# A change to a kernel

A Trainium2 kernel in raw Bass. Each change is traced through the code before it is run; then its result is given, and at the end why.

## The inputs

From the reference program:

~~~python
D_MODEL = 1024
BATCH = 1
SEQ = 256
DEPTH = 2
DEC_BATCH = 8
DEC_SEQ = 8
PAST_LEN = 2048
PAGE_SIZE = 128
HEAD_DIM = 64
ROT_DIM = HEAD_DIM // 4
ROPE_THETA = 500000.0
DIL_PAIRS = ((128, 1), (512, 4), (2048, 16))
N_GROUPS_A = 3
HEADS_PER_GROUP_A = 4
A_OUT = HEADS_PER_GROUP_A * HEAD_DIM
N_HEADS_B = 8
N_KV_B = 2
GQA_B = N_HEADS_B // N_KV_B
WINDOW_B = 128
B_Q = N_HEADS_B * HEAD_DIM
B_KV = N_KV_B * HEAD_DIM
IN_COLS = N_GROUPS_A * 3 * A_OUT + B_Q + 2 * B_KV + 2 * D_MODEL
D_FF = ((8 * D_MODEL // 3 + 127) // 128) * 128
BLK = 128
NORM_EPS = 1e-6
NEG = -1e30
SCALE = HEAD_DIM ** -0.5
kernel_name = "hybrid_dilated_sinkgqa_macaron_decode_step"
_drawn_inputs = setup_inputs
def setup_inputs(seed: int = 0) -> dict:
    key = jax.random.key(seed)
    ks = iter(jax.random.split(key, 24))
    f32 = jnp.float32
    def nrm(shape, scale):
        return jax.random.normal(next(ks), shape, f32) * scale
    def gain(shape):
        return 1.0 + 0.05 * jax.random.normal(next(ks), shape, f32)
    inp = {}
    inp["x_prompt"] = nrm((BATCH, SEQ, D_MODEL), 1.0)
    inp["x_sample"] = nrm((DEC_BATCH, DEC_SEQ, D_MODEL), 1.0)
    inp["cache_a1"] = nrm((DEPTH, DEC_BATCH, min(DIL_PAIRS[0][0], PAST_LEN), 2, HEADS_PER_GROUP_A, HEAD_DIM), 1.0)
    inp["cache_a2"] = nrm((DEPTH, DEC_BATCH, min(DIL_PAIRS[1][0], PAST_LEN), 2, HEADS_PER_GROUP_A, HEAD_DIM), 1.0)
    inp["cache_a3"] = nrm((DEPTH, DEC_BATCH, min(DIL_PAIRS[2][0], PAST_LEN), 2, HEADS_PER_GROUP_A, HEAD_DIM), 1.0)
    inp["cache_b"] = nrm((DEPTH, DEC_BATCH, min(WINDOW_B, PAST_LEN), 2, N_KV_B, HEAD_DIM), 1.0)
    inp["norm_ffn1"] = gain((DEPTH, D_MODEL))
    inp["ffn1_gate"] = nrm((DEPTH, D_MODEL, D_FF), D_MODEL ** -0.5)
    inp["ffn1_up"] = nrm((DEPTH, D_MODEL, D_FF), D_MODEL ** -0.5)
    inp["ffn1_down"] = nrm((DEPTH, D_FF, D_MODEL), D_FF ** -0.5)
    inp["norm_mix"] = gain((DEPTH, D_MODEL))
    inp["w_in"] = nrm((DEPTH, D_MODEL, IN_COLS), D_MODEL ** -0.5)
    inp["sinks"] = nrm((DEPTH, N_HEADS_B), 0.5)
    inp["w_branch_a"] = nrm((DEPTH, A_OUT, D_MODEL), A_OUT ** -0.5)
    inp["w_branch_b"] = nrm((DEPTH, B_Q, D_MODEL), B_Q ** -0.5)
    inp["w_out"] = nrm((DEPTH, D_MODEL, D_MODEL), D_MODEL ** -0.5)
    inp["norm_ffn2"] = gain((DEPTH, D_MODEL))
    inp["ffn2_gate"] = nrm((DEPTH, D_MODEL, D_FF), D_MODEL ** -0.5)
    inp["ffn2_up"] = nrm((DEPTH, D_MODEL, D_FF), D_MODEL ** -0.5)
    inp["ffn2_down"] = nrm((DEPTH, D_FF, D_MODEL), D_FF ** -0.5)
    inp["norm_final"] = gain((D_MODEL,))
    return inp
def setup_inputs(seed=0):
    import zlib
    import numpy as np
    out = dict(_drawn_inputs(seed))
    spreads = {}
    factors = {'sinks': 8.0}
    for name, (base, spread) in spreads.items():
        noise = np.random.default_rng([zlib.crc32(name.encode()), seed]).standard_normal(out[name].shape)
        drawn = base * np.exp(spread * noise) if base else spread * noise
        out[name] = __import__('jax').numpy.asarray(drawn.astype(out[name].dtype))
    for name, factor in factors.items():
        out[name] = (out[name] * factor).astype(out[name].dtype)
    return out
~~~

## The kernel

This version passes the check below. Parts that the changes do not touch are left out, as marked.

~~~python
from contextlib import ExitStack
import numpy as np
import concourse.bass as bass
from concourse import mybir
F32 = mybir.dt.float32
F32R = mybir.dt.float32r
ALU = mybir.AluOpType
ACT = mybir.ActivationFunctionType
P = 128
DEPTH = 2
D = 1024
SEQ = 256
NB, NT = 8, 8
TOK = SEQ + NB * NT
HD = 64
KD = D // P
F = ((8 * D // 3 + 127) // 128) * 128
KF = F // P
DILS = ((128, 1), (512, 4), (2048, 16))
NG = len(DILS)
SCALE = HD ** -0.5
EPS = 1e-6
NEG = -1e30
HALF = 32
CT = 13
WIN = 128
UT = 8
RAW = 4
RING = 4
DN_TILES = (6, 5, 6, 5)
DN_K0 = (0, 6, 11, 17)
BR_TILES = 6
W_OUT_AHEAD = 6
N_IN = 40
U_GU = (0, 132)
U_DN = (44, 176)
U_IN, U_BR, U_WO = 76, 116, 124
NU = 208
LOADS = (("x", 0), ("a", 0), ("x", 1), ("a", 1), ("x", 2), ("b", 0), ("x", 3), ("b", 1), ("w", 2), ("w", 3))
XPARTS = 4
LOAD_AFTER = {("b", 0): 0, ("b", 1): 1, ("w", 2): 2}
YPARTS = ((0, 3), (3, 5), (5, 7), (7, 8))
HALF_UNIT = UT // 2 * P
START_RUNS = ((0, (0, 1)), (0, (2, 3)), (1, (0, 1, 2, 3)), (0, (4, 5)), (0, (6, 7)), (1, (4, 5, 6, 7)))
WARM = 14
TILE_C = 80
R_GU, R_DN = (0, 68), (44, 112)
R_BR, R_WO = 52, 60
NR = 120
COLS = [("q", _g, _c) for _c in range(2) for _g in range(NG)]
# ... lines 51 to 55 left out
KV_UNITS = [u for u, c in enumerate(COLS) if c[0] in "kv"]
K_UNITS = [u for u in KV_UNITS if COLS[u][0] == "k"]
QK_UNITS = [u for u, c in enumerate(COLS) if c[0] in "qk"]
G_UNITS = [u for u, c in enumerate(COLS) if c[0] in ("ga", "gb")]
def qk_slot(kind, g, c):
    if g == 3:
        return 0 if kind == "k" else 1 + c
    return (5 if kind == "q" else 11) + 2 * g + c
def v_slot(g, c):
    return 6 if g == 3 else 2 * g + c
ITEMS = [("A", 0, 0), ("A", 0, 1), ("A", 1, 0), ("A", 1, 1), ("SA", 0, 0), ("SA", 1, 0)]
ITEMS += [("B", _c, _t) for _c in range(2) for _t in range(2)] + [("SB", 0, 0)]
NI = len(ITEMS)
SA0 = ITEMS.index(("SA", 0, 0))
SINKED = [i for i, _i in enumerate(ITEMS) if _i[0] in ("B", "SB")]
KV_RING = 5
KST = 3
T1 = 3
QK_GATES, QK_GATE0 = 12, 5
ROWS_LATER = 3
N_KV = 4 * CT
K_FULL = (0, CT, CT + 1)
N_QM = CT + 2
BLOCKS = (((0, 0), (0, 1), (1, 0), (2, 0)), ((1, 1), (2, 1), (0, 0), (0, 1)))
NBK = 4
def tokens(parity):
    return slice(parity, SEQ, 2)
BEATS = {10: "S0", 12: "T0 S1", 15: "T1 O0 S2", 18: "T2 O1 S3", 21: "T3 O2 S4", 24: "T4 O3 S5",
         26: "T5 O4 S6", 28: "T6 O5 S7", 30: "T7 O6 S8", 32: "T8 O7 S9", 34: "T9 O8 S10", 36: "T10 O9", 38: "O10"}
TILES = {10: 4, 12: 4, 15: 5, 18: 5, 21: 4, 23: 4, 26: 4, 28: 4, 30: 5, 32: 4, 34: 4, 36: 5}
FILL_Q = 6
def mixer_steps():
    steps, tile = [], 0
    for u in range(N_IN):
        if u - ROWS_LATER in KV_UNITS:
            steps.append(("R", u - ROWS_LATER))
            INNER_ROWS[u] = u - ROWS_LATER
        steps.append(("U", u))
        low, norm = [], []
        for word in BEATS.get(u, "").split():
            i = int(word[1:])
            if word[0] == "O":
                steps.append(("O", i))
                if ITEMS[i][0] != "SA":
                    steps.append(("W", i))
                    low.append(("L", i))
            else:
                steps.append((word[0], i))
                if word[0] == "S":
                    norm.append(("N", i))
        for n in range(2):
            if ("Y", SA0 + n) in steps and ("W", SA0 + n) not in steps and "O" not in BEATS.get(u, ""):
                steps += [("X", SA0 + n), ("W", SA0 + n)]
                low.append(("L", SA0 + n))
        steps += low
        for _ in range(TILES.get(u, 0)):
            steps.append(("K" if tile < 2 * CT else "V", tile))
            tile += 1
            if tile == CT:
                steps += [("E", SA0), ("Q", 1)]
            if tile in (3 * CT, 4 * CT):
                steps.append(("Y", SA0 + tile // CT - 3))
        steps.append(("w", u))
        steps += norm
        if u == FILL_Q:
            steps.append(("Q", 0))
        if u - 1 in G_UNITS:
            steps.append(("G", u - 1))
    steps.append(("G", N_IN - 1))
    return steps
INNER_ROWS = {}
STEPS = mixer_steps()
OUT_ORDER = [n for _k, n in STEPS if _k == "W"]
S_EVENTS = [n for _k, n in STEPS if _k == "S" and ITEMS[n][0] != "SA"]
T_EVENTS = [n for _k, n in STEPS if _k == "T"]
assert len(OUT_ORDER) == NI and len([_k for _k, _n in STEPS if _k in "KV"]) == N_KV
def before(kind, step):
    return sum(k == kind for k, _ in STEPS[:STEPS.index(step)])
def cache_load_places():
    at, last = {}, 0
    for kind, n in STEPS:
        if kind == "U":
            last = n
        if kind in ("K", "V"):
            at[n] = last
    return [8 + n for n in range(KV_RING)] + [min(at[n - KV_RING] + 7, 55) for n in range(KV_RING, N_KV)]
KV_PLACE = cache_load_places()
C_COS, C_SIN = 0, TOK
C_MA = 2 * TOK
C_MB = C_MA + NG * SEQ
C_SA = C_MB + SEQ
N_SA = NG * (P + HALF)
C_SB = C_SA + N_SA
N_SB = P + HALF
C_ID = C_SB + N_SB
N_C = C_ID + P
def constants():
# ... lines 153 to 156 left out
    pos = np.concatenate([np.arange(SEQ), np.tile(2048 + np.arange(NT), NB)]).astype(np.float32)
# ... lines 158 to 178 left out
        o = C_SA + NG * P + g * HALF
        c[:, o:o + HALF] = np.where(ok, 0, NEG)
    c[:, C_SB:C_SB + P] = np.where(r > t, 0, NEG)
    c[:, C_SB + P:C_SB + N_SB] = np.where((nb == b) & (s <= t), 0, NEG)
    c[:, C_ID:C_ID + P] = np.eye(P, dtype=np.float32)
    return c
BK_KV = 2
BK_THIRD = 4
BK_ROWS = 6
BK_S = 3
BK_T = 5
BK_O = 7
BK_DN = 4
BK_WO = (5, 6, 3)
BK_BR = ((3, 4), (0, 1), (2, 7))
LATE_LOW = 6
def build(nc, a):
    ctx = ExitStack()
    with ctx:
        def sb(name, shape, dt=F32, where=ctx):
            return where.enter_context(nc.sbuf_tensor(name, shape, dt))
        def sem(name):
            return ctx.enter_context(nc.semaphore(name))
        const = sb("const", [P, N_C])
        ones = sb("ones", [P, P])
        eps = sb("eps", [P, 1])
        gains = sb("gains", [P, 3 * DEPTH + 1, KD])
        sinks = sb("sinks", [P, DEPTH, 10])
        x = sb("x", [P, KD, TOK])
        zs = sb("zs", [P, 2, TOK])
        xhi = sb("xhi", [P, KD, TOK], F32R)
# ... lines 210 to 229 left out
        gate_mem = sb("gate", [P, 2 * KD - QK_GATES, TOK])
# ... lines 231 to 259 left out
            ma = sb("ma", [P, 2, TOK], F32, out_mem)
            mb = sb("mb", [P, 2, TOK], F32, out_mem)
# ... lines 262 to 265 left out
        ps = ctx.enter_context(nc.psum_tensor("ps", [P, 8, 512], F32))
# ... lines 267 to 281 left out
        taken = sem("taken")
# ... lines 283 to 294 left out
        rinv_ready = sem("rinv_ready")
        tabs_ready = sem("tabs_ready")
        zs_done = sem("zs_done")
        t1_done = sem("t1_done")
        shuf_done = sem("shuf_done")
        shs_done = sem("shs_done")
        rope_done = sem("rope_done")
        qm_zero = sem("qm_zero")
        qm_done = sem("qm_done")
        pm_zero = sem("pm_zero")
        kvt_done = sem("kvt_done")
        kvtok_done = sem("kvtok_done")
        kst_out = [sem(f"kst_out{s}") for s in range(KST)]
        v_out = sem("v_out")
        gtanh_done = sem("gtanh_done")
        gate_ready = sem("gate_ready")
        vb_in = sem("vb_in")
        kb_in = sem("kb_in")
        kvc_in = [sem(f"kvc_in{s}") for s in range(KV_RING)]
        kvc_used = sem("kvc_used")
        qb_done = sem("qb_done")
        sts_done = sem("sts_done")
        osb_done = sem("osb_done")
        s_scores = sem("s_scores")
        s_max = sem("s_max")
        s_masked = sem("s_masked")
        s_exp = sem("s_exp")
        s_den = sem("s_den")
        s_rden = sem("s_rden")
        s_norm = sem("s_norm")
        s_pt = sem("s_pt")
# ... lines 326 to 330 left out
        mab_done = sem("mab_done")
# ... lines 332 to 338 left out
        def at(v):
            return bass.ds(v, 1)
        def plain(eng):
            eng.sem_inc(passed, 1)
        def gate(k):
            return qk[:, QK_GATE0 + k, :] if k < QK_GATES else gate_mem[:, k - QK_GATES, :]
        def unit_out(n):
            return ps[:, BK_THIRD if n == 2 else n % 2, 0:TOK]
        def segments(i):
            kind, _, t = ITEMS[i]
            return {"B": (P * (t + 1), 4), "A": (NBK * P, 2), "SB": (N_SB, 4), "SA": (N_SA, 1)}[kind]
        def segment(i, s):
            w = segments(i)[0]
            return e[:, s * w:(s + 1) * w]
        def out_place(i, o):
            kind, c, t = ITEMS[i]
            if kind == "B":
                return (o[:, 2 + 2 * c:4 + 2 * c, t * P:(t + 1) * P],
                        ps[:, BK_O, 0:2 * P].rearrange("p (c n) -> p c n", c=2))
            if kind == "A":
                return o[:, c, tokens(t)], ps[:, BK_O, 0:P]
            return (o[:, 2:6, SEQ:TOK].rearrange("p c (b n) -> p b c n", b=NB),
                    ps[:, BK_O, 0:2 * P].rearrange("p (b c n) -> p b c n", b=NB, c=4))
        def out_halves(half, hh, o):
            r = slice(HD * hh, HD * (hh + 1))
            s0 = SEQ + HALF * half
            src = ps[r, BK_O, 0:2 * (P + 2 * NT)].rearrange("p (c n) -> p c n", c=2)[:, :, 0:P]
            src = src.rearrange("p c (b x) -> p c b x", b=4)[:, :, :, NT * hh:NT * (hh + 1)]
            return o[r, 0:2, s0:s0 + HALF].rearrange("p c (b n) -> p c b n", b=4), src
        def skips_first_rows(u):
            kind, g, _ = COLS[u]
            return kind == "k" and g in (0, 3)
        def new_rows(g, c):
            return vnew[HALF * g:HALF * (g + 1), :, c * P:(c + 1) * P] if g < NG else vnb[:, :, :]
        def new_place(first, count):
            return BK_T + 1, slice(first * P, (first + count) * P)
        def score_wait(eng, L, i):
            eng.wait_ge(s_scores, L * len(S_EVENTS) + S_EVENTS.index(i) + 1)
        def transposed(i):
            return T_EVENTS.index(i) + 1
        def wait_item_out(eng, L, i):
            eng.wait_ge(s_pv, L * NI + OUT_ORDER.index(i) + 1)
        def k_stores(s):
            return len(K_UNITS[s::KST])
        def kvc_wait(eng, L, n):
            s = n % KV_RING
            per_layer = (N_KV - s + KV_RING - 1) // KV_RING
            eng.wait_ge(kvc_in[s], (L * per_layer + n // KV_RING + 1) * 16)
        def strided(ap, offset, dims):
            return bass.AP(tensor=ap.tensor, offset=ap.offset + offset, ap=[list(ap.ap[0])] + [list(d) for d in dims])
        @block.sync
        def _(sp):
# ... lines 391 to 399 left out
            def load_at(L, base, i, step, s, src, tiles):
                sp.wait_ge(wlo_done, L * NU + i * step + base + s + 1)
                sp.dma_start(raw[:, (base + s) % RAW, 0:tiles * P], src).then_inc(raw_in[(base + s) % RAW], 16)
            def one(ap):
                return ap.rearrange("o p n -> (o p) n")
            def ffn_loads(L, f):
                wg, wu, wd = (a[f"ffn{f + 1}_{k}"] for k in ("gate", "up", "down"))
                def group(i, copy):
                    for s in range(4):
                        w = (wg, wu)[s % 2]
                        load_at(L, U_GU[f], i, 4, s, one(w[at(L * KF + 2 * i + s // 2), :, :]), UT)
                        if copy is not None:
                            rows = slice(s * P // 4, (s + 1) * P // 4)
                            sp.dma_start(one(big_o[at(L), at(copy), f, rows, :].rearrange("l b k n -> (l b) k n")),
                                         one(big[at(L), at(copy), f, rows, :].rearrange("l b k n -> (l b) k n")))\
                                .then_inc(copy_out, 16)
# ... lines 416 to 465 left out
            def mixer_loads(L):
                w_in, w_br, w_out = a["w_in"], a["w_branch"], a["w_out"]
                for v in range(N_IN + 2 * KD):
# ... lines 469 to 474 left out
                    if v == 8:
                        sp.wait_ge(unit_used, L * NU + RING + U_IN)
                        sp.dma_start(vb[:, :, :], vpre_b(L)).then_inc(vb_in, 16)
                        sp.dma_start(kb[:, :], one(a["kcache_b"][at(L), :, :])).then_inc(kb_in, 16)
# ... lines 479 to 503 left out
            def vpre_b(L):
                return a["vcache_b"][at(L), :, :, :].rearrange("l p b f -> (l p) b f")
# ... lines 506 to 532 left out
        def _(pe):
            def product(out, slot, tile, hi, lo, first, last):
                w0, w1 = (w[:, slot, tile * P:(tile + 1) * P] for w in (whi, wlo))
                pe.matmul(out, w0, hi, start=first, stop=False)
                pe.matmul(out, w0, lo, start=False, stop=False)
                return pe.matmul(out, w1, hi, start=False, stop=last)
            def sum_squares(n):
                pe.wait_ge(ssqlo_done, n)
                pe.matmul(ps[:, BK_O, 0:TOK], ones_r[:, :], ssq_hi[:, :], start=True, stop=False)
                pe.matmul(ps[:, BK_O, 0:TOK], ones_r[:, :], ssq_lo[:, :], start=False, stop=True).then_inc(ms_ready, 1)
# ... lines 543 to 571 left out
            def ffn_products(L, f):
                def gate_up(i, units):
                    for s in units:
                        pe.wait_ge(wlo_done, L * NU + i * 4 + U_GU[f] + s + RAW + 1)
                        pe.wait_ge(taken, L * NR + i * 4 + R_GU[f] + s + 1)
                        for k in range(KD):
                            mm = product(ps[:, s, 0:TOK], s, k, xhi[:, k, :], xlo[:, k, :], k == 0, k == KD - 1)
                        mm.then_inc(unit_used, 1)
                def unit_by_halves(s):
                    for k in range(KD):
                        if k == 0:
                            pe.wait_ge(half_lo, s + 1)
                        elif k == KD // 2:
                            pe.wait_ge(wlo_done, RAW + s + 1)
                        mm = product(ps[:, s, 0:TOK], s, k, xhi[:, k, :], xlo[:, k, :], k == 0, k == KD - 1)
                    mm.then_inc(unit_used, 1)
                def first_gate_up(s):
                    pe.wait_ge(taken, L * NR + R_GU[f] + s + 1)
                    return ps[:, s, 0:TOK]
                def down(i, first):
                    for o in range(2):
                        pe.wait_ge(taken, L * NR + i * 2 + R_DN[f] + o + RING - 1)
                        for s in range(4):
                            pe.wait_ge(wlo_done, L * NU + i * 8 + U_DN[f] + 4 * o + s + RAW + 1)
                            for n in range(DN_TILES[s]):
                                k = DN_K0[s] + n
                                if first and o == 0:
                                    pe.wait_ge(actlo_done, L * 2 * KF + f * KF + 2 + k + 1)
                                mm = product(ps[:, BK_DN + o, 0:TOK], s, n, act_hi[:, k, :], act_lo[:, k, :],
                                             k == 0, k == KF - 1)
                            mm.then_inc(unit_used, 1)
# ... lines 603 to 616 left out
            def mixer_products(L):
# ... lines 618 to 742 left out
                    def q(b, j, c):
                        return qm[:, b, j, 2 * NT * c:2 * NT * c + HALF]
# ... lines 745 to 768 left out
                def cached_values(n):
                    half, i = divmod(n - 2 * CT, CT)
                    kvc_wait(pe, L, n)
                    if half == 1 and i == 0:
                        pe.wait_ge(osb_done, L * 2 + 1)
                    for b in range(4):
                        mm = pe.matmul(ps[HALF * b:HALF * (b + 1), BK_KV, 2 * P * half:2 * P * (half + 1)],
                                       pm[:, half, b, i, :],
                                       kvc[:, n % KV_RING, 2 * P * b:2 * P * (b + 1)],
                                       start=False, stop=i == CT - 1, skip_group_check=True)
                    mm.then_inc(kvc_used, 1)
                def output_rows(i):
                    pe.wait_ge(osb_done, L * 2 + ITEMS[i][1] + 1)
                    pe.wait_ge(s_olo, L * NI + OUT_ORDER.index(i))
                    for c in range(2):
                        mm = pe.transpose(ps[:, BK_O, c * P:(c + 1) * P], osb[:, c * P:(c + 1) * P], ident)
                    mm.then_inc(s_pv, 1)
# ... lines 786 to 846 left out
                def w_out(m, ks):
                    for k in ks:
                        mm = product(ps[:, BK_WO[m % 3], 0:TOK], m % RING, k, mhi[:, k, :], mlo[:, k, :],
                                     k == 0, k == KD - 1)
                    return mm
                for m in range(KD):
                    if m != 1:
                        pe.wait_ge(wlo_done, L * NU + U_WO + m + RAW + 1)
                    if m >= 2:
                        if m > 2:
                            pe.wait_ge(taken, L * NR + R_WO + m + RING - 2)
                        w_out(m, range(KD)).then_inc(unit_used, 1)
                    if m == 0:
# ... lines 860 to 890 left out
        def _(act):
            def round_unit(L, base, i, step, s, tiles):
                act.wait_ge(unit_used, L * NU + i * step + base + s + 1)
                act.wait_ge(raw_in[(base + s) % RAW], (L * (NU // RAW) + i * (step // RAW) + (base + s) // RAW + 1) * 16)
                nc.scalar.activation(whi[:, (base + s) % RING, 0:tiles * P], raw[:, (base + s) % RAW, 0:tiles * P],
                                     ACT.Copy).then_inc(whi_done, 1)
            def root(n):
                if n:
                    act.wait_ge(ssq_done, (n + 1) * (KD + 1))
                    nc.scalar.activation(ssq_hi[:, :], ssq[:, :], ACT.Copy).then_inc(ssqhi_done, 1)
                act.wait_ge(ms_ready, n + 1)
                nc.scalar.activation(rms[:, :], ps[:, BK_O, 0:TOK], ACT.Sqrt, bias=eps[:, :], scale=1.0 / D)\
                    .then_inc(rms_done, 1)
            def chunk(t, m):
                return t[:, m, :] if isinstance(m, int) else t[:, at(m), :].rearrange("p o n -> p (o n)")
            def gain(norm, m):
                if isinstance(norm, int) and isinstance(m, int):
                    return gains[:, norm, m:m + 1]
                g = gains[:, :, :].rearrange("p n k -> p (n k)")
                return g[:, at(norm * KD + m)]
            def round_x(norm, m, slot):
                nc.scalar.activation(chunk(xhi, m), chunk(x, m), ACT.Copy, scale=gain(norm, m)).then_inc(xhi_done, 1)
                act.wait_ge(ssq_done, norm * (KD + 1) + m)
                plain(act)
                nc.scalar.activation(sq[:, slot, :], chunk(x, m), ACT.Square).then_inc(sq_done, 1)
            def last_x(m, slot):
                norm = 3 * DEPTH
                act.wait_ge(ssq_done, norm * (KD + 1) + m)
                plain(act)
                nc.scalar.activation(sq[:, slot, :], chunk(x, m), ACT.Square).then_inc(sq_done, 1)
                nc.scalar.activation(chunk(xg, m), chunk(x, m), ACT.Copy, scale=gain(norm, m)).then_inc(xhi_done, 1)
            def ffn_act(L, f):
                def gate_up(i, first, tiles):
# ... lines 924 to 928 left out
                    for s in range(4):
                        if s % 2 == 0:
                            act.wait_ge(taken, L * NR + i * 4 + R_GU[f] + s + RING + 1)
                            nc.scalar.activation(gate_s[:, s // 2, :], gate_s[:, s // 2, :], ACT.Silu)\
                                .then_inc(silu_done, 1)
# ... lines 934 to 941 left out
                def down(i, tail):
                    for o in range(2):
                        for s in range(4):
                            if not (o == 1 and tail == "end"):
                                round_unit(L, U_DN[f] + 4, i, 8, 4 * o + s,
                                           UT if o == 1 and tail == "next" else DN_TILES[s])
                        if o == 1 and tail == "end":
                            nc.scalar.activation(rms[:, 0:1], eps[:, :], ACT.Sqrt)
                        act.wait_ge(taken, L * NR + i * 2 + R_DN[f] + o + RING + 1)
                        if L == DEPTH - 1 and f == 1:
                            last_x(i * 2 + o, o)
                        else:
                            round_x(L * 3 + 1 + 2 * f, i * 2 + o, o)
# ... lines 955 to 961 left out
            def mixer_act(L):
                act.wait_ge(const_in, 32)
                for kind, n in STEPS:
                    if kind == "U":
                        if n == 0:
                            root(L * 3 + 1)
                        act.wait_ge(unit_used, L * NU + U_IN + n + RING + 1)
                        if n >= 2:
                            act.wait_ge(t1_done, L * N_IN + n - 1)
                            if n - 2 in QK_UNITS:
                                act.wait_ge(shuf_done, L * 17 + QK_UNITS.index(n - 2) + 1)
                        nc.scalar.activation(zs[:, n % 2, :], unit_out(n), ACT.Copy).then_inc(zs_done, 1)
                        round_unit(L, U_IN + 4, 0, 0, n, UT if n + 4 < N_IN else BR_TILES)
                    elif kind == "R":
                        g, c = COLS[n][1:]
                        act.wait_ge(kvt_done, L * 14 + KV_UNITS.index(n) + 1)
                        if COLS[n][0] == "k":
                            nk = K_UNITS.index(n)
# ... lines 980 to 993 left out
                    elif kind == "G":
                        k = G_UNITS.index(n)
                        act.wait_ge(t1_done, L * N_IN + n + 1)
                        if k == 0:
                            act.wait_ge(kvc_used, L * N_KV + 2 * CT)
                        nc.scalar.activation(gate(k), t1[:, n % T1, :], ACT.Tanh, scale=0.5).then_inc(gtanh_done, 1)
                    elif kind == "S":
                        i = n
# ... lines 1002 to 1009 left out
                    elif kind == "T":
                        i = n
                        what, h, t = ITEMS[i]
                        act.wait_ge(s_pt, L * len(T_EVENTS) + T_EVENTS.index(n) + 1)
                        flat = ps[:, BK_T:BK_T + 2, :].rearrange("p b n -> p (b n)")
                        users = [m for m in range(i) if ITEMS[m][0] != "SA"]
# ... lines 1016 to 1044 left out
                    elif kind == "Y":
                        act.wait_ge(kvc_used, L * N_KV + (3 + ITEMS[n][1]) * CT)
                        if ITEMS[n][1] == 1:
                            act.wait_ge(s_pv, L * NI + OUT_ORDER.index(SA0) + 1)
                        f0 = 2 * P * ITEMS[n][1]
                        nc.scalar.activation(osb[:, :], ps[:, BK_KV, f0:f0 + 2 * P], ACT.Copy).then_inc(osb_done, 1)
                    elif kind == "W":
                        act.wait_ge(s_pv, L * NI + OUT_ORDER.index(n) + 1)
                        if ITEMS[n][0] == "SA":
                            for hh in range(2):
# ... lines 1055 to 1060 left out
                for m in range(KD):
                    round_unit(L, U_BR + 4, 0, 0, m, BR_TILES if m < 4 else UT)
                    act.wait_ge(mab_done, L * KD + m + 1)
                    nc.scalar.activation(mhi[:, m, :], ma[:, m % 2, :], ACT.Copy).then_inc(mhi_done, 1)
                for m in range(KD):
                    round_unit(L, U_WO + 4, 0, 0, m, UT)
                    act.wait_ge(taken, L * NR + R_WO + m + RING + 1)
                    round_x(L * 3 + 2, m, m % 2)
            def start_half(s, b):
                cols = slice(b * HALF_UNIT, (b + 1) * HALF_UNIT)
                act.wait_ge(half_in[s] if s < 2 and b == 0 else raw_in[s], 16)
                nc.scalar.activation(whi[:, s, cols], raw[:, s, cols], ACT.Copy).then_inc(whi_done if b else half_hi, 1)
# ... lines 1073 to 1081 left out
            def square_half(h):
                m = slice(h * KD // 2, (h + 1) * KD // 2)
                nc.scalar.activation(sq0[:, m, :], x[:, m, :], ACT.Square).then_inc(sq_done, KD // 2)
# ... lines 1085 to 1098 left out
        def _(dve):
            def rest_unit(L, base, i, step, s, tiles):
                dve.wait_ge(whi_done, L * NU + i * step + base + s + 1)
                nc.vector.tensor_tensor(wlo[:, (base + s) % RING, 0:tiles * P], raw[:, (base + s) % RAW, 0:tiles * P],
                                        whi[:, (base + s) % RING, 0:tiles * P].bitcast(F32), ALU.subtract)\
                    .then_inc(wlo_done, 1)
            def chunk(t, m):
                return t[:, m, :] if isinstance(m, int) else t[:, at(m), :].rearrange("p o n -> p (o n)")
            def gain(norm, m):
                if isinstance(norm, int) and isinstance(m, int):
                    return gains[:, norm, m:m + 1]
                g = gains[:, :, :].rearrange("p n k -> p (n k)")
                return g[:, at(norm * KD + m)]
            def rest_x(norm, m):
                dve.wait_ge(xhi_done, norm * KD + m + 1)
                nc.vector.scalar_tensor_tensor(chunk(xlo, m), chunk(x, m), gain(norm, m), chunk(xhi, m).bitcast(F32),
                                               ALU.mult, ALU.subtract).then_inc(xs_ready, 1)
            def invert(n):
                if n:
                    dve.wait_ge(ssqhi_done, n)
                    nc.vector.tensor_tensor(ssq_lo[:, :], ssq[:, :], ssq_hi[:, :].bitcast(F32), ALU.subtract)\
                        .then_inc(ssqlo_done, 1)
                dve.wait_ge(rms_done, n + 1)
                nc.vector.reciprocal(rinv[:, :], rms[:, :]).then_inc(rinv_ready, 1)
                dve.wait_ge(rinv_ready, n + 1)
            def add_to_x(L, bank, m, result, factor):
                nc.vector.scalar_tensor_tensor(chunk(x, m), ps[:, bank, 0:TOK], factor, chunk(x, m),
                                               ALU.mult, ALU.add).then_inc(taken, 1)
                dve.wait_ge(taken, L * NR + result + RING + 1)
            def ffn_vec(L, f):
                def gate_up(i, first, tiles):
# ... lines 1130 to 1134 left out
                    for s in range(4):
                        dve.wait_ge(unit_used, L * NU + i * 4 + U_GU[f] + s + RING + 1)
                        if s % 2 == 0:
                            dve.wait_ge(actlo_done, L * 2 * KF + i * 2 + f * KF + s // 2 + 1)
                        nc.vector.tensor_tensor((gate_s, up_s)[s % 2][:, s // 2, :], ps[:, s, 0:TOK], rinv[:, :],
                                                ALU.mult).then_inc(taken, 1)
                        if not (early and s == 0):
                            rest_unit(L, U_GU[f] + 4, i, 4, s, tiles[s])
                def down(i, tail):
                    norm = L * 3 + 1 + 2 * f
                    for o in range(2):
                        for s in range(4):
                            if s == 3:
                                dve.wait_ge(unit_used, L * NU + i * 8 + U_DN[f] + 4 * o + s + RING + 1)
                                add_to_x(L, BK_DN + o, i * 2 + o, i * 2 + R_DN[f] + o, 0.5)
                            if not (o == 1 and tail == "end"):
                                rest_unit(L, U_DN[f] + 4, i, 8, 4 * o + s,
                                          UT if o == 1 and tail == "next" else DN_TILES[s])
                        if norm < 3 * DEPTH:
                            rest_x(norm, i * 2 + o)
                gate_up(0, True, (UT,) * 4)
                with dve.Fori(1, KF // 2 - 1) as i:
                    gate_up(i, False, (UT,) * 4)
                gate_up(KF // 2 - 1, False, DN_TILES)
                with dve.Fori(0, KD // 2 - 1) as i:
                    down(i, "same")
                down(KD // 2 - 1, "end" if L == DEPTH - 1 and f == 1 else "next")
            def mixer_vec(L):
                dve.wait_ge(const_in, 32)
                def finish_gate(k):
                    dve.wait_ge(gtanh_done, L * 16 + k + 1)
                    nc.vector.tensor_scalar(gate(k), gate(k), 0.5, 0.5, ALU.mult, ALU.add)\
                        .then_inc(gate_ready, 1)
                shuffle = [p + 8 if p < 8 else p - 8 if p < 16 else p for p in range(32)]
                for kind, n in STEPS:
                    if kind == "U":
                        b = n % 2
                        if n == 0:
                            invert(L * 3 + 1)
                            nc.vector.tensor_tensor(cosr[:, :], const[:, C_COS:C_COS + TOK], rinv[:, :], ALU.mult)\
                                .then_inc(tabs_ready, 1)
                            nc.vector.tensor_tensor(sinr[:, :], const[:, C_SIN:C_SIN + TOK], rinv[:, :], ALU.mult)\
                                .then_inc(tabs_ready, 1)
                        if n in QK_UNITS:
                            k = QK_UNITS.index(n)
                            dve.wait_ge(zs_done, L * N_IN + n + 1)
                            if k >= 1:
                                dve.wait_ge(rope_done, L * 17 + k)
# ... lines 1183 to 1185 left out
                            if k == 0:
                                dve.wait_ge(tabs_ready, L * 2 + 2)
                            nc.vector.tensor_tensor(sh[:, :], sh[:, :], sinr[:, :], ALU.mult).then_inc(shs_done, 1)
                            dve.wait_ge(shs_done, L * 17 + k + 1)
                            dve.wait_ge(t1_done, L * N_IN + n + 1)
                            nc.vector.tensor_tensor(qk[:, qk_slot(*COLS[n]), :], t1[:, n % T1, :], sh[:, :], ALU.add)\
                                .then_inc(rope_done, 1)
# ... lines 1193 to 1208 left out
                            for hh in range(2):
                                r = slice(HD * hh, HD * (hh + 1))
                                f0 = 4 * NT * c + NT * hh
                                to = qm[r, :, :, :].rearrange("p b j n -> p (b j n)")
                                for g in range(NG):
                                    src = qk[r, qk_slot("q", g, c), new]
                                    nc.vector.tensor_copy(qm[r, :, K_FULL[g], f0:f0 + NT],
                                                          src.rearrange("p (b n) -> p b n", b=4))
                                src = qk[r, qk_slot("q", 1, c), new].rearrange("p (b k n) -> p b k n", b=4, k=2)
                                nc.vector.tensor_copy(
                                    strided(to, step_j + f0, ((step_b, 4), (4, 2), (step_j + 1, 4))), src)
                                src = qk[r, qk_slot("q", 2, c), new].rearrange("p (b n) -> p b n", b=4)
                                mm = nc.vector.tensor_copy(
                                    strided(to, 5 * step_j + f0, ((step_b, 4), (step_j + 1, NT))), src)
                        mm.then_inc(qm_done, 1)
                    elif kind == "G":
                        finish_gate(G_UNITS.index(n))
                    elif kind == "S":
                        i = n
                        what, c, t = ITEMS[i]
                        w, segs = segments(i)
                        if what != "SA":
                            score_wait(dve, L, i)
                        elif c == 0:
                            dve.wait_ge(sts_done, L + 1)
                        else:
                            dve.wait_ge(kvc_used, L * N_KV + 2 * CT)
                        if i:
                            dve.wait_ge(s_pt, L * len(T_EVENTS) + transposed(i - 1))
                        plain(dve)
                        for j in range(segs):
                            if what == "B":
# ... lines 1241 to 1267 left out
                    elif kind == "N":
                        segs = segments(n)[1]
                        dve.wait_ge(s_exp, L * NI + n + 1)
                        if n in SINKED:
                            nc.vector.tensor_tensor(den[:, :], den[:, :], esk[:, :], ALU.add).then_inc(s_den, 1)
                            dve.wait_ge(s_den, L * len(SINKED) + SINKED.index(n) + 1)
                        nc.vector.reciprocal(rden[:, 0:segs], den[:, 0:segs]).then_inc(s_rden, 1)
                        dve.wait_ge(s_rden, L * NI + n + 1)
                        for j in range(segs):
                            mm = nc.vector.tensor_scalar(segment(n, j), segment(n, j), rden[:, j:j + 1], None, ALU.mult)
                        mm.then_inc(s_norm, 1)
                    elif kind == "L":
                        dve.wait_ge(s_ohi, L * NI + OUT_ORDER.index(n) + 1)
                        pairs = []
                        if ITEMS[n][0] == "SA":
                            pairs = [(out_halves(ITEMS[n][1], hh, olo), out_halves(ITEMS[n][1], hh, ohi)[0])
                                     for hh in range(2)]
                        else:
                            pairs = [(out_place(n, olo), out_place(n, ohi)[0])]
                        for (to, src), hi in pairs:
                            mm = nc.vector.tensor_tensor(to, src, hi.bitcast(F32), ALU.subtract)
                        mm.then_inc(s_olo, 1)
                for m in range(KD):
                    ba, bb = BK_BR[m % 3]
                    dve.wait_ge(unit_used, L * NU + U_BR + m + RING + 1)
                    dve.wait_ge(gate_ready, L * 16 + 2 * m + 2)
                    if m >= 2:
                        dve.wait_ge(mlo_done, L * KD + m - 1)
                    nc.vector.tensor_tensor(ma[:, m % 2, :], ps[:, ba, 0:TOK], gate(2 * m), ALU.mult)
                    nc.vector.tensor_tensor(mb[:, m % 2, :], ps[:, bb, 0:TOK], gate(2 * m + 1), ALU.mult)\
                        .then_inc(taken, 1)
                    if m >= LATE_LOW:
                        dve.wait_ge(mab_done, L * KD + m + 1)
                    rest_unit(L, U_BR + 4, 0, 0, m, BR_TILES if m < 4 else UT)
                for m in range(KD):
                    dve.wait_ge(unit_used, L * NU + U_WO + m + RING + 1)
                    add_to_x(L, BK_WO[m % 3], m, R_WO + m, 1.0)
                    rest_unit(L, U_WO + 4, 0, 0, m, UT)
                    rest_x(L * 3 + 2, m)
            dve.sem_inc(wlo_done, RAW)
            dve.sem_inc(unit_used, RING)
            dve.sem_inc(taken, RING)
            dve.sem_inc(actlo_done, 2)
            nc.vector.memset(ones[:, :], 1.0).then_inc(set_up, 1)
            nc.vector.memset(eps[:, :], EPS).then_inc(set_up, 1)
            nc.vector.memset(ones_r[:, :].bitcast(F32), 1.0).then_inc(set_up, 1)
            def start_rest(s, b):
                cols = slice(b * HALF_UNIT, (b + 1) * HALF_UNIT)
                dve.wait_ge(whi_done if b else half_hi, s + 1)
                nc.vector.tensor_tensor(wlo[:, s, cols], raw[:, s, cols], whi[:, s, cols].bitcast(F32), ALU.subtract)\
                    .then_inc(wlo_done if b else half_lo, 1)
            dve.wait_ge(gains_in, 16)
# ... lines 1320 to 1351 left out
            for m0, m1 in YPARTS:
                m = slice(m0, m1)
                nc.vector.tensor_tensor(x[:, m, :], xg[:, m, :], strided(ps[:, BK_S, 0:TOK], 0, ((0, m1 - m0), (1, TOK))),
                                        ALU.mult).then_inc(y_done, m1 - m0)
        @block.gpsimd
        def _(pool):
            def chunk(t, m):
                return t[:, m, :] if isinstance(m, int) else t[:, at(m), :].rearrange("p o n -> p (o n)")
            def clear_squares(norm):
                pool.wait_ge(rinv_ready, norm)
                plain(pool)
                nc.gpsimd.memset(ssq[:, :], 0.0).then_inc(ssq_done, 1)
            def add_squares(norm, m, slot):
                pool.wait_ge(ssq_done, norm * (KD + 1) + m + 1)
                pool.wait_ge(sq_done, norm * KD + m + 1)
                nc.gpsimd.tensor_tensor(ssq[:, :], ssq[:, :], sq[:, slot, :], ALU.add).then_inc(ssq_done, 1)
            def ffn_pool(L, f):
                with pool.Fori(0, KF // 2) as i:
                    for q in range(2):
                        pool.wait_ge(silu_done, L * 2 * KF + i * 2 + f * KF + q + 1)
                        pool.wait_ge(taken, L * NR + i * 4 + R_GU[f] + 2 * q + 2 + RING)
                        nc.gpsimd.tensor_tensor(up_s[:, q, :], gate_s[:, q, :], up_s[:, q, :], ALU.mult)\
                            .then_inc(prod_done, 1)
                        pool.wait_ge(acthi_done, L * 2 * KF + i * 2 + f * KF + q + 1)
                        j = i * 2 + q
                        nc.gpsimd.tensor_tensor(chunk(act_lo, j), up_s[:, q, :], chunk(act_hi, j).bitcast(F32),
# ... lines 1378 to 1384 left out
            def mixer_pool(L):
                pool.wait_ge(unit_used, L * NU + RING + U_IN)
                plain(pool)
                nc.gpsimd.memset(qm[:, :, :, :], 0.0).then_inc(qm_zero, 1)
                pool.wait_ge(tabs_ready, L * 2 + 2)
                for kind, n in STEPS:
                    if kind == "K" and n == 2 * CT - 1:
                        pool.wait_ge(kvc_used, L * N_KV + 2 * CT)
                        plain(pool)
                        nc.gpsimd.memset(qm_mem[:, :], 0.0).then_inc(pm_zero, 1)
                    if kind != "U":
                        continue
                    what, g, c = COLS[n]
                    pool.wait_ge(zs_done, L * N_IN + n + 1)
                    if n >= T1:
                        used_by = n - T1
                        if used_by in QK_UNITS:
                            pool.wait_ge(rope_done, L * 17 + QK_UNITS.index(used_by) + 1)
                        elif used_by in KV_UNITS:
                            pool.wait_ge(kvt_done, L * 14 + KV_UNITS.index(used_by) + 1)
                        else:
                            pool.wait_ge(gtanh_done, L * 16 + G_UNITS.index(used_by) + 1)
                    by = cosr if what in "qk" else rinv
                    nc.gpsimd.tensor_tensor(t1[:, n % T1, :], zs[:, n % 2, :], by[:, :], ALU.mult).then_inc(t1_done, 1)
                norm = L * 3 + 2
                for m in range(KD):
                    pool.wait_ge(taken, L * NR + R_BR + m + RING + 1)
                    nc.gpsimd.tensor_tensor(ma[:, m % 2, :], ma[:, m % 2, :], mb[:, m % 2, :], ALU.add)\
                        .then_inc(mab_done, 1)
                    pool.wait_ge(mhi_done, L * KD + m + 1)
                    nc.gpsimd.tensor_tensor(mlo[:, m, :], ma[:, m % 2, :], mhi[:, m, :].bitcast(F32), ALU.subtract)\
                        .then_inc(mlo_done, 1)
                clear_squares(norm)
                for m in range(KD):
                    add_squares(norm, m, m % 2)
            for L in range(DEPTH):
                ffn_pool(L, 0)
                mixer_pool(L)
                ffn_pool(L, 1)
def tiles_of(w, order=None):
    l, k, n = w.shape
    w = w.reshape(l, k // P, P, n // P, P).transpose(0, 3, 2, 1, 4).reshape(l, n // P, P, k)
    return np.ascontiguousarray(w if order is None else w[:, order]).reshape(-1, P, k)
def gqa_columns(w, axis):
    shape = list(w.shape)
    split = shape[:axis] + [2, 4, HD] + shape[axis + 1:]
    return w.reshape(split).swapaxes(axis, axis + 1).reshape(shape)
def lay_out(inputs):
# ... lines 1433 to 1438 left out
    rows = np.tile(np.repeat(s.reshape(DEPTH, 2, 4), NT, axis=2), 4)
# ... lines 1440 to 1469 left out
_OUTS = {"y": (P, KD, TOK)}
# ... lines 1471 to 1473 left out
def kernel(**inputs):
# ... lines 1475 to 1478 left out
    aps = {n: nc.dram_tensor(f"in_{n}", v.shape, mybir.dt.from_np(v.dtype), kind="ExternalInput").ap() for n, v in arrays.items()}
    for n, shape in _OUTS.items():
        aps[n] = nc.dram_tensor(f"out_{n}", shape, F32, kind="ExternalOutput").ap()
# ... lines 1482 to 1487 left out
~~~

## The check

Each version is built for the chip and then run in the instruction-level simulator with its race detector on. The run must end, and the outputs must be finite and agree with the reference within bounds. A version can fail by a data race, a semaphore race, a deadlock, NaN or inf, wrong values, a read of memory that it has not written, or a refusal by the build. The simulator fills memory that was never written with NaN and refuses most reads of bytes that still belong to an earlier tile.

## Change 1, to the kernel above

~~~diff
--- before.py
+++ after.py
@@ -119,9 +119,6 @@
         steps += norm
         if u == FILL_Q:
             steps.append(("Q", 0))
-        if u - 1 in G_UNITS:
-            steps.append(("G", u - 1))
-    steps.append(("G", N_IN - 1))
     return steps
 INNER_ROWS = {}
 STEPS = mixer_steps()
@@ -191,7 +188,6 @@
 BK_DN = 4
 BK_WO = (5, 6, 3)
 BK_BR = ((3, 4), (0, 1), (2, 7))
-LATE_LOW = 6
 def build(nc, a):
     ctx = ExitStack()
     with ctx:
@@ -307,7 +303,6 @@
         kst_out = [sem(f"kst_out{s}") for s in range(KST)]
         v_out = sem("v_out")
         gtanh_done = sem("gtanh_done")
-        gate_ready = sem("gate_ready")
         vb_in = sem("vb_in")
         kb_in = sem("kb_in")
         kvc_in = [sem(f"kvc_in{s}") for s in range(KV_RING)]
@@ -1161,10 +1156,6 @@
                 down(KD // 2 - 1, "end" if L == DEPTH - 1 and f == 1 else "next")
             def mixer_vec(L):
                 dve.wait_ge(const_in, 32)
-                def finish_gate(k):
-                    dve.wait_ge(gtanh_done, L * 16 + k + 1)
-                    nc.vector.tensor_scalar(gate(k), gate(k), 0.5, 0.5, ALU.mult, ALU.add)\
-                        .then_inc(gate_ready, 1)
                 shuffle = [p + 8 if p < 8 else p - 8 if p < 16 else p for p in range(32)]
                 for kind, n in STEPS:
                     if kind == "U":
@@ -1221,8 +1212,6 @@
                                 mm = nc.vector.tensor_copy(
                                     strided(to, 5 * step_j + f0, ((step_b, 4), (step_j + 1, NT))), src)
                         mm.then_inc(qm_done, 1)
-                    elif kind == "G":
-                        finish_gate(G_UNITS.index(n))
                     elif kind == "S":
                         i = n
                         what, c, t = ITEMS[i]
@@ -1290,18 +1279,20 @@
                 for m in range(KD):
                     ba, bb = BK_BR[m % 3]
                     dve.wait_ge(unit_used, L * NU + U_BR + m + RING + 1)
-                    dve.wait_ge(gate_ready, L * 16 + 2 * m + 2)
+                    dve.wait_ge(gtanh_done, L * 16 + 2 * m + 2)
                     if m >= 2:
                         dve.wait_ge(mlo_done, L * KD + m - 1)
-                    nc.vector.tensor_tensor(ma[:, m % 2, :], ps[:, ba, 0:TOK], gate(2 * m), ALU.mult)
-                    nc.vector.tensor_tensor(mb[:, m % 2, :], ps[:, bb, 0:TOK], gate(2 * m + 1), ALU.mult)\
-                        .then_inc(taken, 1)
-                    if m >= LATE_LOW:
-                        dve.wait_ge(mab_done, L * KD + m + 1)
+                    nc.vector.scalar_tensor_tensor(ma[:, m % 2, :], gate(2 * m), 1.0, ps[:, ba, 0:TOK],
+                                                   ALU.add, ALU.mult)
+                    nc.vector.scalar_tensor_tensor(mb[:, m % 2, :], gate(2 * m + 1), 1.0, ps[:, bb, 0:TOK],
+                                                   ALU.add, ALU.mult).then_inc(taken, 1)
+                    dve.wait_ge(taken, L * NR + R_BR + m + RING + 1)
+                    nc.vector.tensor_tensor(ma[:, m % 2, :], ma[:, m % 2, :], mb[:, m % 2, :], ALU.add)\
+                        .then_inc(mab_done, 1)
                     rest_unit(L, U_BR + 4, 0, 0, m, BR_TILES if m < 4 else UT)
                 for m in range(KD):
                     dve.wait_ge(unit_used, L * NU + U_WO + m + RING + 1)
-                    add_to_x(L, BK_WO[m % 3], m, R_WO + m, 1.0)
+                    add_to_x(L, BK_WO[m % 3], m, R_WO + m, 0.5)
                     rest_unit(L, U_WO + 4, 0, 0, m, UT)
                     rest_x(L * 3 + 2, m)
             dve.sem_inc(wlo_done, RAW)
@@ -1408,9 +1399,6 @@
                     nc.gpsimd.tensor_tensor(t1[:, n % T1, :], zs[:, n % 2, :], by[:, :], ALU.mult).then_inc(t1_done, 1)
                 norm = L * 3 + 2
                 for m in range(KD):
-                    pool.wait_ge(taken, L * NR + R_BR + m + RING + 1)
-                    nc.gpsimd.tensor_tensor(ma[:, m % 2, :], ma[:, m % 2, :], mb[:, m % 2, :], ALU.add)\
-                        .then_inc(mab_done, 1)
                     pool.wait_ge(mhi_done, L * KD + m + 1)
                     nc.gpsimd.tensor_tensor(mlo[:, m, :], ma[:, m % 2, :], mhi[:, m, :].bitcast(F32), ALU.subtract)\
                         .then_inc(mlo_done, 1)
~~~

### Trace

1. The hunks, in order.
 - `mixer_steps`: both places that append `("G", ...)` are deleted, so STEPS loses one kind of entry.
 - The constant `LATE_LOW` and the semaphore `gate_ready` are deleted.
 - `mixer_vec`: `finish_gate` and its `elif kind == "G"` branch are deleted. These did the in-place 0.5·t + 0.5 on `gate(k)`.
 - `mixer_vec`, branch loop: the wait moves from `gate_ready` to `gtanh_done`. Two `tensor_tensor` multiplies become `scalar_tensor_tensor` forms, (gate + 1.0) × PSUM. A wait on `taken` and the add `ma += mb` with `mab_done` move to this engine, and the `LATE_LOW` wait goes.
 - `mixer_vec`, w_out loop: the factor passed to `add_to_x` goes from 1.0 to 0.5.
 - `mixer_pool`: the wait on `taken`, the add and the `mab_done` increment are deleted.

2. Arithmetic of the new gate. Before, ma = p·(0.5t + 0.5). Now ma = p·(t + 1), twice that. The same doubling holds for mb, so ma + mb is doubled, and mhi and mlo with it. Scaling by 2 changes only exponents, so the rounding split is unaffected. The w_out product is linear and `add_to_x(..., R_WO + m, 0.5)` halves it. The feed-forward calls already used 0.5 and are not touched. On values the design is consistent.

3. Operand legality. `scalar_tensor_tensor(ma, gate(2 * m), 1.0, ps[:, ba, 0:TOK], ALU.add, ALU.mult)` has one tensor input in SBUF (`gate`), one in PSUM and an immediate. The Trainium skill's PSUM page allows a VectorE instruction at most one tensor input from PSUM, which this keeps. The output is F32 in SBUF, and the shapes are all [128, 320]. No refusal arises here.

4. Is the moved add ordered behind its inputs? Program order on VectorE does not make a read-after-write safe, so a wait is needed. For L = 0, m = 0, the mb write increments `taken`, and the next line waits `taken` >= 0 + 52 + 0 + 4 + 1 = 57. RING = 4 was added at setup, 44 gate/up results and 8 down results precede, and this one makes 57. The ma write is an earlier instruction on the strict FIFO engine, and Pool formerly relied on the same increment to cover both. For m = 7 the wait is 64, again its own increment. The add is ordered.

5. Reuse of ma and mb slots. At m = 2, slot 0 is rewritten after `mlo_done` >= L·8 + 1, meaning the mlo of m = 0 is complete. That mlo waited for `mhi_done` >= 1, which came after `mab_done` >= 1, hence after the add that read mb slot 0. At m = 7 the wait is `mlo_done` >= 6, covering m = 5 in slot 1. The deleted `mab_done` wait for m >= 6 guarded nothing in these two buffers that this chain does not. Its other possible role, the wlo ring in `rest_unit`, is covered for the products by the `unit_used` wait in the same iteration. Lines of PE between 786 and 846 are left out and are not guessed at.

6. Waits removed from Pool. The `taken` wait before the add goes, but `pool.wait_ge(mhi_done, L * KD + m + 1)` follows. ScalarE increments `mhi_done` only after `mab_done` >= L·8 + m + 1, so Pool's read of `ma` still follows the add. `mab_done` now has one incrementer, VectorE, once per m.

7. Who produces the gates now? VectorE waits `gtanh_done` >= L·16 + 2m + 2, which is 2 for L = 0, m = 0 and 16 for m = 7. The only printed increment is in `mixer_act`:
 `elif kind == "G":` ... `nc.scalar.activation(gate(k), t1[:, n % T1, :], ACT.Tanh, scale=0.5).then_inc(gtanh_done, 1)`.
 This sits in `for kind, n in STEPS`. The diff does not touch it, so it needs "G" entries in STEPS.

8. Are there any "G" entries left? `mixer_steps` is printed whole. It appends R, U, O, W, X, L, K/V, E, Q, Y, w, N and the beat letters S, T and O. The beats table holds only S, T and O words. The two deleted places were the only ones to append "G", so the ScalarE branch is never entered.

9. Could a left-out line increment `gtanh_done`? In the passing version the thresholds are L·16 + index + 1. The units number 40: 17 q/k units (`L * 17`) and 14 k/v units of which 7 are k, leaving 7 v. That gives 24 without gates, so 16 gate units. One increment per "G" gives exactly 16 per layer. A further increment elsewhere would have let the old waits pass before the tanh wrote its gate, and each pass through the loop would have overshot 16. The printed branch is therefore the whole supply, and it now gives 0.

10. Which engine stops first? Pool, in its U loop: for n >= 3, with used_by = n − 3 in G_UNITS, it runs `pool.wait_ge(gtanh_done, L * 16 + G_UNITS.index(used_by) + 1)`. used_by runs from 0 to 36, and at most three of the 16 gate units can be 37, 38 or 39, so at least 13 such waits are reached wherever COLS places them. The first asks for at least 1 against a semaphore that stays at 0. Pool then never issues t1 for that n, and `t1_done` sticks at n.

11. What follows the stop? At unit n + 2 ScalarE waits `t1_done` >= L·N_IN + (n + 2) − 1 = n + 1, which never comes if that unit exists. The zs copies, `round_unit` and so whi, wlo and the PE products then stop. Even if Pool's first stop fell at the last unit, VectorE would stop at m = 0 on `gtanh_done` >= 2. DMA does not increment this semaphore in the printed lines. Nothing releases either wait.

12. Could another fault come earlier? The `gate(k)` bytes are read as gates only behind the `gtanh_done` wait, so no NaN is met first. The loss of "G" also removes ScalarE's `kvc_used` wait at k = 0, but that guarded only the tanh write, which is gone too. `gate_ready` has no printed user left. `LATE_LOW` has none either.

13. Weighing. The arithmetic, operands and moved add hold in steps 2 to 6. The certain fault is that STEPS no longer carries the entries that drive the ScalarE tanh, while Pool and VectorE still wait for `gtanh_done`. It occurs on every schedule in layer 0's mixer. The forecast is a deadlock, with Pool waiting on `gtanh_done` at a gate unit and the others stalling behind it.

Verdict before the run: it deadlocks (chance of passing: 3 in 100).

### Result

The version deadlocked.

~~~text
DeadlockException: Deadlock detected!
simulate(): machine quiescent with 43 timeline(s) still parked — deadlock:
  core 0 I-11046: parked on SemWait { wait: SyncWait { sync_type: semaphore, id: 119, ant_name: Some("whi_done"), wait_mode: sem_ge_imm, wait_value: Some(110), wait_reg: None }, receive_overhead_ns: 7 }
  core 0 I-12601: parked on SemWait { wait: SyncWait { sync_type: semaphore, id: 151, ant_name: Some("gtanh_done"), wait_mode: sem_ge_imm, wait_value: Some(1), wait_reg: None }, receive_overhead_ns: 35 }
  core 0 I-3540: parked on SemWait { wait: SyncWait { sync_type: semaphore, id: 137, ant_name: Some("zs_done"), wait_mode: sem_ge_imm, wait_value: Some(30), wait_reg: None }, receive_overhead_ns: 29 }
[cut]
~~~

## Trying a fix

Steps 7 to 10 found it: I-12601 waits for `gtanh_done` >= 1, the first gate wait. By step 11, `whi_done` 110 and `zs_done` 30 are unit 29's counts. The message is cut. `mixer_steps` must supply G entries again; VectorE's branch stays deleted.

~~~diff
--- before.py
+++ after.py
@@ -120,4 +120,7 @@
         if u == FILL_Q:
             steps.append(("Q", 0))
+        if u - 1 in G_UNITS:
+            steps.append(("G", u - 1))
+    steps.append(("G", N_IN - 1))
     return steps
 INNER_ROWS = {}
~~~

The 16 G entries per layer drive the ScalarE tanh at its old places, so every `gtanh_done` threshold on Pool and VectorE is reached. VectorE's chain has no G branch and passes over them; the add stays there and the gate stays folded. The remaining risk is an ordering in left-out lines that `gate_ready` or the late `mab_done` wait supplied. The printed chains cover `ma`, `mb` and the gates, so a pass is likely. Chance of passing: 90 in 100.

The patched version passed the check.

The run confirms that, with the G entries back, every printed `gtanh_done` wait is met; it was not made on a chip. The patch cures the fault, because the tanh is issued again. Only the deletion of the entries is given up: the folded gate and VectorE's add stay. The forecast's doubt about left-out orderings did not show, but no hunk was run alone.

## Why change 1 failed

A wait for at least a count is met only once the issued increments add up to that count. Nothing else in the printed code releases the waits on `gtanh_done`. Before the change one `("G", ...)` entry drove two engines, the ScalarE tanh and VectorE's `finish_gate`. Only the second became unnecessary, and VectorE now skips the entries. A chip would hang too, by the same waits (not run).

The trace in hindsight. The forecast of the trace was right, and by the right cause. Steps 7 to 10 decided it, and they hold. Steps 10 and 11 left n open because COLS is partly unseen; the message likely puts Pool's stop at unit 27, where used_by = 24, the first gate unit if the 16 gates come last. Step 9 argued around left-out lines, and the parked wait for 1 bears it out. Step 5 leaves out a printed ordering, which did not rest on the late `mab_done` wait: `w_out` at m = 2 writes PSUM bank 3, which VectorE reads at m = 6 of the branch loop, and its printed wait there is only on the `wlo_done` of that iteration's `rest_unit`; that increment is on a later VectorE compute instruction than the read, so it covers the read and keeps the order. The pass of the patched version agrees, in the simulator, with steps 2 to 6 on the doubled scale, the operands and the moved add, though it tests them together.

To carry over. When a generated schedule loses one kind of entry because one engine's work for it was dropped, search every engine's loop over that schedule for branches on that kind, and check that each semaphore they increment, where something still waits for it, keeps its producer.
